# A change to a kernel

A Trainium2 kernel in Tile. Each change is traced through the code before it is run; then its result is given, and at the end why.

## The inputs

From the reference program:

~~~python
D_MODEL = 2048
BATCH = 1
SEQ = 512
DEPTH = 2
CHUNK = 64
Q_BLOCK = 128
MIX_WIDTH = D_MODEL
DIFF_WIDTH = MIX_WIDTH // 2
MLA_WIDTH = MIX_WIDTH - DIFF_WIDTH
DIFF_HEAD_DIM = 64
DIFF_HEADS = DIFF_WIDTH // (2 * DIFF_HEAD_DIM)
MLA_V_DIM = 128
MLA_HEADS = MLA_WIDTH // MLA_V_DIM
MLA_NOPE = 128
MLA_ROPE = 64
MLA_Q_LORA = 512
MLA_KV_LORA = 256
ROPE_BASE = 10000.0
REL_BUCKETS = 32
REL_MAX_DIST = 128
N_BIAS_HEADS = 2 * DIFF_HEADS
EPS = 1e-6
NEG = -1e30
SPLIT_SIZES = (
    DIFF_HEADS * 2 * DIFF_HEAD_DIM,
    DIFF_HEADS * 2 * DIFF_HEAD_DIM,
    DIFF_HEADS * 2 * DIFF_HEAD_DIM,
    MLA_Q_LORA,
    MLA_KV_LORA,
    MLA_ROPE,
    MIX_WIDTH,
)
IN_WIDTH = sum(SPLIT_SIZES)
kernel_name = 'hybrid_diffattn_mla_chunk_causal'
_drawn_inputs = setup_inputs
def setup_inputs(seed: int = 0) -> dict:
    key = jax.random.key(seed)
    ks = jax.random.split(key, 12)
    def nrm(k, shape, s):
        return jax.random.normal(k, shape, jnp.float32) * s
    return {
        'x': nrm(ks[0], (BATCH, SEQ, D_MODEL), 1.0),
        'norm_g': 1.0 + nrm(ks[1], (DEPTH, D_MODEL), 0.02),
        'w_in': nrm(ks[2], (DEPTH, D_MODEL, IN_WIDTH), D_MODEL ** -0.5),
        'diff_lambda': nrm(ks[3], (DEPTH, 4, DIFF_HEAD_DIM), 0.1),
        'diff_subln_g': 1.0 + nrm(ks[4], (DEPTH, 2 * DIFF_HEAD_DIM), 0.02),
        'mla_q_norm_g': 1.0 + nrm(ks[5], (DEPTH, MLA_Q_LORA), 0.02),
        'mla_w_q_b': nrm(ks[6], (DEPTH, MLA_Q_LORA, MLA_HEADS * (MLA_NOPE + MLA_ROPE)), MLA_Q_LORA ** -0.5),
        'mla_kv_norm_g': 1.0 + nrm(ks[7], (DEPTH, MLA_KV_LORA), 0.02),
        'mla_w_kv_b': nrm(ks[8], (DEPTH, MLA_KV_LORA, MLA_HEADS * (MLA_NOPE + MLA_V_DIM)), MLA_KV_LORA ** -0.5),
        'w_out': nrm(ks[9], (DEPTH, MIX_WIDTH, D_MODEL), MIX_WIDTH ** -0.5),
        'rel_bias': nrm(ks[10], (REL_BUCKETS, N_BIAS_HEADS), 0.2),
        'final_norm_g': 1.0 + nrm(ks[11], (D_MODEL,), 0.02),
    }
def setup_inputs(seed=0):
    import zlib
    import numpy as np
    out = dict(_drawn_inputs(seed))
    spreads = {}
    factors = {'norm_g': 3.033,
     'diff_lambda': 3.33,
     'diff_subln_g': 6.784,
     'mla_q_norm_g': 8.0,
     'mla_kv_norm_g': 8.0,
     'final_norm_g': 2.907}
    for name, (base, spread) in spreads.items():
        noise = np.random.default_rng([zlib.crc32(name.encode()), seed]).standard_normal(out[name].shape)
        drawn = base * np.exp(spread * noise) if base else spread * noise
        out[name] = __import__('jax').numpy.asarray(drawn.astype(out[name].dtype))
    for name, factor in factors.items():
        out[name] = (out[name] * factor).astype(out[name].dtype)
    return out
~~~

## The kernel

This version passes the check below.

~~~python
import math
from contextlib import ExitStack
import numpy as np
import concourse.bass as bass
import concourse.tile as tile
from concourse import mybir
from concourse._compat import with_exitstack
from concourse.masks import make_identity
F32 = mybir.dt.float32
F32R = mybir.dt.float32r
AF = mybir.ActivationFunctionType
ALU = mybir.AluOpType
AX = mybir.AxisListType
P = 128
S = 512
NSB = S // P
D = 2048
KD = D // P
DEPTH = 2
CHUNK = 64
DH = 64
HEADS = 8
NOPE = 128
ROPE = 64
QL = 512
KVL = 256
QH = NOPE + ROPE
BUCKETS = 32
MAX_DIST = 128
MAPS = 16
EPS = 1e-6
NEG = -1e30
LOW = -3.0e38
NVEC = 640
O_DQ, O_DK, O_DV, O_CQ, O_CKV, O_GATE = 0, 1024, 2048, 3072, 3584, 3904
RAW, BUFS = 2, 4
DLAG = (0, 1, 2, 3, 5)
MLAG = (0, 2, 3, 4)
PACE = 1.365
SQ_DVE = (0, 2)
EDGE = ((11, 13, 19, 21), (17, 23, 25, 28))
MIX_NORM = (-0.11, 0.63)
MIX_DIFF = (0.08, 1.0)
MIX_LAST = (0.05, 0.95)
MIX_LAT = (0.09, 0.97)
MIX_QR = (0.4, 1.0)
MIX_MLA = ((0.0, 1.0), (0.03, 1.0), (0.03, 1.0), (0.0, 1.0))
@with_exitstack
def tile_hybrid_trunk(ctx, tc, x, norm_g, w_in, diff_lambda, diff_subln_g, mla_q_norm_g,
                      mla_w_q_b, mla_kv_norm_g, mla_w_kv_b, w_out, rel_bias, final_norm_g,
                      onehot, cos2, sin1, out):
    nc = tc.nc
    x = x[0]
    out = out[0]
    sp = nc.sync
    def pool(name, bufs, space=None):
        kw = {} if space is None else {"space": space}
        return ctx.enter_context(tc.tile_pool(name=name, bufs=bufs, **kw))
    const = pool("const", 1)
    big = pool("big", 16)
    rawp = pool("raw", RAW)
    whip = pool("whi", BUFS)
    wlop = pool("wlo", BUFS)
    vp = pool("v", 2)
    smp = pool("sm", 4)
    ptp = pool("pt", 2)
    bip = pool("bias", 2)
    tp = pool("tmp", 4)
    op = pool("o", 2)
    stp = pool("st", 14)
    keep = pool("keep", 4)
    krp = pool("kr", 1)
    klp = pool("kl", 2)
    pj = pool("pj", 4, bass.MemoryType.PSUM)
    at = pool("at", 4, bass.MemoryType.PSUM)
    dr = pool("dr", 1, bass.MemoryType.DRAM)
    def B(shape, dtype, name):
        return big.tile(shape, dtype, tag="B", name=name)
    def T(name, pl=None, tag="T"):
        return (pl or tp).tile([P, 512], F32, tag=tag, name=name)
    def stat(name):
        return stp.tile([P, 8], F32, tag="st", name=name)
    def bank(name):
        return at.tile([P, 512], F32, tag="at", name=name)
    def acopy(out, in_, scale=1.0):
        nc.scalar.activation(out, in_, AF.Copy, scale=scale)
    units = []
    def add_unit(srcs, nk, w):
        units.append((srcs, nk, w))
        return len(units) - 1
    def in_units(l, cols, nk):
        w = sum(c for _, c in cols)
        ids = []
        for k0 in range(0, KD, nk):
            n = min(nk, KD - k0)
            srcs, off = [], 0
            for c0, cw in cols:
                srcs.append((off, cw, w_in[l, k0 * P:(k0 + n) * P, c0:c0 + cw].rearrange("(k p) c -> p k c", p=P)))
                off += cw
            ids.append((add_unit(srcs, n, w), k0, n))
        return ids
    def out_units(l, c, kbase):
        ids = []
        for k0 in range(0, 8, 2):
            r0 = (kbase + k0) * P
            src = w_out[l, r0:r0 + 2 * P, c * 512:(c + 1) * 512].rearrange("(k p) c -> p k c", p=P)
            ids.append((add_unit([(0, 512, src)], 2, 512), k0, 2))
        return ids
    def qr_units(l):
        ids = []
        for k0 in range(0, 4, 2):
            srcs = []
            for h in range(HEADS):
                c0 = h * QH + NOPE
                srcs.append((h * ROPE, ROPE, mla_w_q_b[l, k0 * P:(k0 + 2) * P, c0:c0 + ROPE].rearrange("(k p) c -> p k c", p=P)))
            ids.append((add_unit(srcs, 2, 512), k0, 2))
        return ids
    def qn_units(l, j):
        srcs = []
        for t in range(2):
            c0 = (2 * j + t) * QH
            srcs.append((t * NOPE, NOPE, mla_w_q_b[l, :, c0:c0 + NOPE].rearrange("(k p) c -> p k c", p=P)))
        return [(add_unit(srcs, 4, 256), 0, 4)]
    def kv_units(l, j):
        src = mla_w_kv_b[l, :, j * 512:(j + 1) * 512].rearrange("(k p) c -> p k c", p=P)
        return [(add_unit([(0, 512, src)], 2, 512), 0, 2)]
    plan = []
    for l in range(DEPTH):
        g = {}
        g["CQ"] = in_units(l, [(O_CQ, QL)], 2)
        for i in range(4):
            if i:
                g["G", i - 1] = in_units(l, [(O_GATE + (i - 1) * 256, 256)], 4)
            g["V", i] = in_units(l, [(O_DV + i * 256, 256)], 4)
            g["QK", i] = in_units(l, [(O_DQ + i * 256, 256), (O_DK + i * 256, 256)], 2)
        g["G", 3] = in_units(l, [(O_GATE + 3 * 256, 256)], 4)
        for c in range(2):
            g["GM", c] = in_units(l, [(O_GATE + 1024 + c * 512, 512)], 2)
        g["CKV"] = in_units(l, [(O_CKV, KVL + ROPE)], 3)
        g["OD", 0] = out_units(l, 0, 0)
        g["QR"] = qr_units(l)
        for j in range(4):
            g["QN", j] = qn_units(l, j)
            g["KV", j] = kv_units(l, j)
            if j:
                g["OD", j] = out_units(l, j, 0)
        for c in range(4):
            g["OM", c] = out_units(l, c, 8)
        plan.append(g)
    ring = {"dma": 0, "split": 0, "done": 0, "cur": 0}
    raws, splits, aside = {}, {}, []
    def emit_dma():
        u = ring["dma"]
        srcs, nk, w = units[u]
        raw = rawp.tile([P, 1024], F32, tag="raw", name="raw")
        view = raw[:, :nk * w].rearrange("p (k w) -> p k w", w=w)
        for off, cw, src in srcs:
            sp.dma_start(out=view[:, :, off:off + cw], in_=src)
        raws[u] = raw
        ring["dma"] += 1
        for _ in range(min(2, len(aside))):
            aside.pop(0)()
    def emit_split():
        u = ring["split"]
        _, nk, w = units[u]
        n = nk * w
        raw = raws.pop(u)
        hi = whip.tile([P, 1024], F32R, tag="whi", name="whi")
        lo = wlop.tile([P, 1024], F32R, tag="wlo", name="wlo")
        nc.scalar.activation(hi[:, :n], raw[:, :n], AF.Copy)
        nc.vector.tensor_tensor(lo[:, :n], raw[:, :n], hi[:, :n].bitcast(F32), op=ALU.subtract)
        splits[u] = (hi[:, :n].rearrange("p (k w) -> p k w", w=w), lo[:, :n].rearrange("p (k w) -> p k w", w=w))
        ring["split"] += 1
    def pump(ahead=2):
        while (ring["split"] < len(units) and ring["split"] - ring["done"] < BUFS
               and ring["split"] <= ring["cur"] + ahead and ring["split"] < ring["dma"]):
            emit_split()
            if ring["dma"] < len(units):
                emit_dma()
    def touch(u, ahead=2):
        ring["cur"] = max(ring["cur"], u)
        pump(ahead)
        return splits[u]
    def finish(u):
        splits.pop(u)
        ring["done"] += 1
    def group(ids, nb, mm, evac, order=None, ahead=2, cost=4):
        banks = {}
        left = {u: nb for u, _, _ in ids}
        seen = dict.fromkeys(range(nb), 0)
        kt = ids[-1][1] + ids[-1][2]
        if order is None:
            order = [(i, b) for i in range(len(ids)) for b in range(nb)]
        def piece(i, b):
            u, k0, n = ids[i]
            hi, lo = touch(u, ahead)
            if b not in banks:
                banks[b] = pj.tile([P, 512], F32, tag="pj", name="pj")
            for k in range(n):
                mm(banks[b], b, hi, lo, k, k0 + k, seen[b] == 0, seen[b] == kt - 1)
                seen[b] += 1
            left[u] -= 1
            if left[u] == 0:
                finish(u)
            if seen[b] == kt:
                evac(b, banks.pop(b))
        return [(ids[i][2] * cost, lambda i=i, b=b: piece(i, b)) for i, b in order]
    def mm3(dst, w, xx, stat_w, first, last):
        (whi, wlo), (xhi, xlo) = w, xx
        if stat_w:
            trio = ((whi, xhi), (whi, xlo), (wlo, xhi))
        else:
            trio = ((xhi, whi), (xlo, whi), (xhi, wlo))
        for t, (a, b) in enumerate(trio):
            nc.tensor.matmul(dst, lhsT=a, rhs=b, start=first and t == 0, stop=last and t == 2)
    def mm_T(act):
        def mm(bk, b, hi, lo, k, kb, first, last):
            c = slice(b * P, (b + 1) * P)
            mm3(bk, (hi[:, k, c], lo[:, k, c]), act(kb), True, first, last)
        return mm
    def mm_S(act, w):
        def mm(bk, b, hi, lo, k, kb, first, last):
            c = slice(b * P, (b + 1) * P)
            ahi, alo = act(kb)
            mm3(bk[:, :w], (hi[:, k, :w], lo[:, k, :w]), (ahi[:, c], alo[:, c]), False, first, last)
        return mm
    later, credit = [], [0.0]
    def run_later(c):
        credit[0] = min(credit[0] + c, 16.0) if later else 0.0
        while later and credit[0] >= later[0][0] * PACE:
            w, it = later.pop(0)
            credit[0] -= w * PACE
            it()
    def flush_later():
        while later:
            later.pop(0)[1]()
    def mix(pieces, items, span=(0.0, 1.0)):
        total = sum(c for c, _ in pieces)
        share = total * (span[1] - span[0]) / max(1e-9, sum(c for c, _ in items))
        items, t, due = list(items), 0.0, total * span[0]
        for c, pc in pieces:
            pc()
            run_later(c)
            t += c
            while items and due + items[0][0] * share * 0.5 <= t:
                w, it = items.pop(0)
                due += w * share
                it()
        for _, it in items:
            it()
    def even(fns):
        return [(1, f) for f in fns]
    def mix_at(pieces, timed):
        timed = list(timed)
        for i, (c, pc) in enumerate(pieces):
            pc()
            run_later(c)
            while timed and timed[0][0] <= i + 1:
                timed.pop(0)[1]()
        return [(n - len(pieces), it) for n, it in timed]
    def pe_t(dst, src):
        nc.tensor.transpose(dst, src, ident)
    def rsqrt(dst, src, n, inv):
        nc.vector.tensor_scalar(out=src, in0=src, scalar1=inv, scalar2=EPS, op0=ALU.mult, op1=ALU.add)
        nc.gpsimd.tensor_tensor(dst, src, mhalf[:, :n], op=ALU.pow)
    with tc.manual_schedule():
        ident = const.tile([P, P], F32, name="ident")
        make_identity(nc, ident)
        mhalf = const.tile([P, 8], F32, name="mhalf")
        nc.gpsimd.memset(mhalf, -0.5)
        xs = {}
        def load_x(src, sb, c):
            if c not in xs:
                xs[c] = B([P, NSB, 512], F32, "xs")
            sp.dma_start(out=xs[c][:, sb, :], in_=src[sb * P:(sb + 1) * P, c * 512:(c + 1) * 512])
        for q in range(4):
            load_x(x, 0, q)
        gsrc = T("gsrc")[:46, :P]
        sp.dma_start(out=gsrc[0:32], in_=norm_g.rearrange("l (k p) -> (l k) p", p=P))
        sp.dma_start(out=gsrc[32:40], in_=mla_q_norm_g.rearrange("l (k p) -> (l k) p", p=P))
        sp.dma_start(out=gsrc[40:44], in_=mla_kv_norm_g.rearrange("l (k p) -> (l k) p", p=P))
        sp.dma_start(out=gsrc[44:46], in_=diff_subln_g)
        emit_dma()
        emit_dma()
        for q in range(4):
            load_x(x, 1, q)
        cosT = const.tile([P, NSB, ROPE], F32, name="cosT")
        sinT = const.tile([P, NSB, ROPE // 2], F32, name="sinT")
        dlam = B([P, DEPTH, 2, 2, DH], F32, "dlam")
        relo = big.tile([BUCKETS, NVEC + MAPS], F32, tag="B", name="oneh")
        oneh, relb = relo[:, :NVEC], relo[:, NVEC:]
        def load_small():
            sp.dma_start(out=relb, in_=rel_bias)
            sp.dma_start(out=oneh, in_=onehot)
            sp.dma_start(out=cosT, in_=cos2.rearrange("(b p) c -> p b c", p=P))
            sp.dma_start(out=sinT, in_=sin1.rearrange("(b p) c -> p b c", p=P))
            sp.dma_start(
                out=dlam.rearrange("p l a b d -> p (l a b d)"),
                in_=diff_lambda.rearrange("l a d -> (l a d)").unsqueeze(0).to_broadcast([P, DEPTH * 4 * DH]),
            )
        gcol = const.tile([P, 46], F32, name="gcol")
        gsub = const.tile([P, DEPTH], F32, name="gsub")
        def setup_gains():
            bk = bank("gbk")
            nc.tensor.transpose(bk[:, :46], gsrc, ident[:46, :46])
            nc.vector.tensor_copy(gcol, bk[:, :46])
            for l in range(DEPTH):
                lam_init = 0.8 - 0.6 * math.exp(-0.3 * l)
                nc.vector.tensor_scalar(out=gsub[:, l:l + 1], in0=gcol[:, 44 + l:45 + l], scalar1=1.0 - lam_init, scalar2=None, op0=ALU.mult)
        def g_norm(l, kb):
            return gcol[:, l * KD + kb:l * KD + kb + 1]
        def g_q(l, kb):
            return gcol[:, 32 + l * 4 + kb:33 + l * 4 + kb]
        def g_kv(l, kb):
            return gcol[:, 40 + l * 2 + kb:41 + l * 2 + kb]
        neglam = const.tile([P, DEPTH], F32, name="neglam")
        def setup_lambda():
            prod = T("lamprod")
            pv = prod[:, :DEPTH * 2 * DH].rearrange("p (l a d) -> p l a d", l=DEPTH, a=2)
            nc.vector.tensor_tensor(pv, dlam[:, :, :, 0, :], dlam[:, :, :, 1, :], op=ALU.mult)
            ls = stat("lams")
            nc.vector.tensor_reduce(out=ls[:, 0:4].rearrange("p (l a) -> p l a", l=DEPTH), in_=pv, op=ALU.add, axis=AX.X)
            nc.scalar.activation(ls[:, 0:4], ls[:, 0:4], AF.Exp)
            for l in range(DEPTH):
                lam_init = 0.8 - 0.6 * math.exp(-0.3 * l)
                nc.vector.scalar_tensor_tensor(
                    out=neglam[:, l:l + 1], in0=ls[:, 2 * l + 1:2 * l + 2], scalar=lam_init,
                    in1=ls[:, 2 * l:2 * l + 1], op0=ALU.subtract, op1=ALU.subtract)
        btab = dr.tile([MAPS, P, NVEC + 1], F32, name="btab")
        vecd = dr.tile([MAPS, NVEC], F32, name="vecd")
        def setup_bias():
            vec = big.tile([MAPS, NVEC], F32, tag="B", name="vec")
            for c0, cw in ((0, 512), (512, NVEC - 512)):
                bk = bank("bvec")
                nc.tensor.matmul(bk[:MAPS, :cw], lhsT=relb, rhs=oneh[:, c0:c0 + cw], start=True, stop=True)
                nc.vector.tensor_copy(vec[:, c0:c0 + cw], bk[:MAPS, :cw])
            sp.dma_start(out=vecd, in_=vec)
            for m in range(MAPS):
                aside.append(lambda m=m: sp.dma_start(out=btab[m, :, 0:NVEC],
                                                      in_=vecd[m].unsqueeze(0).to_broadcast([P, NVEC])))
        def load_bias(h):
            bt = bip.tile([P, 2, 512], F32, tag="bias", name="bt")
            sp.dma_start(out=bt, in_=bass.AP(
                tensor=btab.tensor, offset=btab.offset + 2 * h * P * (NVEC + 1) + P - 1,
                ap=[[NVEC, P], [P * (NVEC + 1), 2], [1, 512]]))
            nc.gpsimd.memset(bt[0:CHUNK, :, 512 - CHUNK:512], NEG)
            return bt
        hT = {}
        def sumsq(ss, col, src, on_dve=False):
            junk = T("junk")
            if on_dve:
                nc.vector.tensor_tensor_reduce(out=junk, in0=src, in1=src, op0=ALU.mult, op1=ALU.add,
                                               scale=1.0, scalar=0.0, accum_out=ss[:, col:col + 1])
            else:
                nc.scalar.activation(junk, src, AF.Square, accum_out=ss[:, col:col + 1])
        def norm_stats(ss):
            tot = stat("tot")
            nc.vector.tensor_reduce(out=tot[:, 0:1], in_=ss[:, 0:4], op=ALU.add, axis=AX.X)
            rs = stat("rs")
            rsqrt(rs[:, 0:1], tot[:, 0:1], 1, 1.0 / D)
            return rs
        def norm_items(l, sb, rs, part):
            bks = {}
            def a(q):
                if sb == 0:
                    hT[l, 0, q] = B([P, 4, S], F32R, "hThi")
                    hT[l, 1, q] = B([P, 4, S], F32R, "hTlo")
                xn = T("xn")
                acopy(xn, xs[q][:, sb, :], scale=rs["rs"][:, 0:1])
                bks[q] = bank("nT")
                for k in range(4):
                    pe_t(bks[q][:, k * P:(k + 1) * P], xn[:, k * P:(k + 1) * P])
                if sb == NSB - 1:
                    xs.pop(q)
            def hl(q):
                return tuple(hT[l, t, q][:, :, sb * P:(sb + 1) * P] for t in range(2))
            def b(q):
                bk = bks.pop(q)
                t = T("nt")
                bks[q] = t.rearrange("p (k s) -> p k s", k=4)
                g4 = gcol[:, l * KD + 4 * q:l * KD + 4 * q + 4].unsqueeze(2).to_broadcast([P, 4, P])
                nc.vector.tensor_tensor(bks[q], bk.rearrange("p (k s) -> p k s", k=4), g4, op=ALU.mult)
                acopy(hl(q)[0], bks[q])
            def c(q):
                hv, lv = hl(q)
                nc.vector.tensor_tensor(lv, bks.pop(q), hv.bitcast(F32), op=ALU.subtract)
            return [lambda f=f, q=q: f(2 * part + q) for f in (a, b, c) for q in range(2)]
        def act_h(l):
            return lambda kb: (hT[l, 0, kb // 4][:, kb % 4, :], hT[l, 1, kb // 4][:, kb % 4, :])
        def transpose_p(qb, st_):
            w = (qb + 1) * P
            bk = bank("pT")
            for kb in range(qb + 1):
                pe_t(bk[:, kb * P:(kb + 1) * P], st_["p"][:, kb * P:(kb + 1) * P])
            st_["pt"] = T("pt", ptp, "pt")
            acopy(st_["pt"][:, :w], bk[:, :w])
        def half(m):
            return slice(m * DH, (m + 1) * DH)
        def split_stack(bk, dst, scale=1.0):
            for m in range(2):
                acopy(dst[half(m), m, :], bk[half(m)], scale=scale)
            for m in range(2):
                nc.vector.scalar_tensor_tensor(
                    out=dst[half(1 - m), m, :], in0=bk[half(m)], scalar=scale, in1=dst[half(m), m, :].bitcast(F32),
                    op0=ALU.mult, op1=ALU.subtract)
        def mm_stack(dst, q, khi, klo, m, first):
            nc.tensor.matmul(dst, lhsT=q[:, m], rhs=khi, start=first, stop=False)
            nc.tensor.matmul(dst, lhsT=q[:, m], rhs=klo, start=False, stop=True)
        def diff_scores(l, hd, qb, bt, st_):
            w = (qb + 1) * P
            mx, sm = stat("mx"), stat("sum")
            s = []
            for m in range(2):
                bk = bank("sc")
                mm_stack(bk[:, :w], hd["qk"][:, 0, :, qb * P:(qb + 1) * P], hd["qk"][:, 1, m, :w], hd["kl"][:, m, :w], m, True)
                sm_t = T("s", smp, "sm")
                nc.vector.tensor_tensor_reduce(
                    out=sm_t[:, :w], in0=bk[:, :w], in1=bt[:, m, 512 - w:512], op0=ALU.add, op1=ALU.max,
                    scale=1.0, scalar=LOW, accum_out=mx[:, m:m + 1])
                s.append(sm_t)
            nc.vector.tensor_scalar(out=mx[:, 2:4], in0=mx[:, 0:2], scalar1=-1.0, scalar2=None, op0=ALU.mult)
            for m in range(2):
                nc.scalar.activation(s[m][:, :w], s[m][:, :w], AF.Exp, bias=mx[:, 2 + m:3 + m], accum_out=sm[:, m:m + 1])
            nc.vector.reciprocal(sm[:, 2:4], sm[:, 0:2])
            nc.vector.scalar_tensor_tensor(out=sm[:, 4:5], in0=sm[:, 3:4], scalar=neglam[:, l:l + 1], in1=sm[:, 0:1],
                                           op0=ALU.mult, op1=ALU.mult)
            nc.vector.scalar_tensor_tensor(out=s[0][:, :w], in0=s[1][:, :w], scalar=sm[:, 4:5], in1=s[0][:, :w],
                                           op0=ALU.mult, op1=ALU.add)
            st_["p"], st_["rc"] = s[0], sm[:, 2:3]
        def mla_scores(qk, par, j, rope, qb, st_):
            w = (qb + 1) * P
            scale = QH ** -0.5
            mx, sm = stat("mx"), stat("sum")
            bk = bank("sc")
            q = slice(qb * P, (qb + 1) * P)
            nc.tensor.matmul(bk[:, :w], lhsT=qk[:, par, q], rhs=qk[:, 2 + par, :w], start=True, stop=False)
            mm_stack(bk[:, :w], rope["q", j // 2][:, j % 2, :, q], rope["k"][:, 0, :w], rope["k"][:, 1, :w], par, False)
            nc.vector.memset(bk[0:CHUNK, w - CHUNK:w], NEG)
            nc.vector.tensor_reduce(out=mx[:, 0:1], in_=bk[:, :w], op=ALU.max, axis=AX.X)
            nc.vector.tensor_scalar(out=mx[:, 1:2], in0=mx[:, 0:1], scalar1=-scale, scalar2=None, op0=ALU.mult)
            s = T("s", smp, "sm")
            nc.scalar.activation(s[:, :w], bk[:, :w], AF.Exp, bias=mx[:, 1:2], scale=scale, accum_out=sm[:, 0:1])
            nc.vector.reciprocal(sm[:, 1:2], sm[:, 0:1])
            nc.vector.tensor_scalar(out=s[:, :w], in0=s[:, :w], scalar1=sm[:, 1:2], scalar2=None, op0=ALU.mult)
            st_["p"] = s
        def pipeline(slots, lag):
            steps = []
            for t in range(len(slots) + lag[-1]):
                fns = [slots[t - d][k] for k, d in enumerate(lag) if 0 <= t - d < len(slots) and k < len(slots[t - d])]
                if fns:
                    w = 2 + t % NSB if t < len(slots) else 2
                    steps += [(w / len(fns), f) for f in fns]
            return steps
        biases = {}
        def diff_items(l, i, qk, v, gate):
            slots = []
            for hp in range(2):
                h = 2 * i + hp
                o_ = {}
                for qb in range(NSB):
                    st_ = {}
                    def a(hp=hp, h=h, qb=qb, st_=st_, o_=o_):
                        if qb == 0:
                            if h not in biases:
                                biases[h] = load_bias(h)
                            o_["o"] = T("o", op, "o")
                            o_["ssq"] = stat("ssq")
                            o_["bt"] = biases.pop(h)
                        if qb == 1 and hp == 0:
                            biases[h + 1] = load_bias(h + 1)
                        diff_scores(l, qk[hp], qb, o_["bt"], st_)
                        if qb == NSB - 1:
                            qk.pop(hp)
                    def b(qb=qb, st_=st_):
                        transpose_p(qb, st_)
                    def c(hp=hp, qb=qb, o_=o_, st_=st_):
                        bk = bank("ov")
                        for kb in range(qb + 1):
                            nc.tensor.matmul(bk[:, :P], lhsT=st_["pt"][:, kb * P:(kb + 1) * P],
                                             rhs=v["t"][:, kb, hp * P:(hp + 1) * P], start=kb == 0, stop=kb == qb)
                        acopy(o_["o"][:, qb * P:(qb + 1) * P], bk[:, :P], scale=st_["rc"])
                        nc.scalar.activation(bk[:, :P], bk[:, :P], AF.Square, scale=st_["rc"],
                                             accum_out=o_["ssq"][:, qb:qb + 1])
                    slot = [a, b, c]
                    if qb == NSB - 1:
                        def d1(o_=o_):
                            rs = stat("ors")
                            rsqrt(rs[:, 0:4], o_["ssq"][:, 0:4], 4, 1.0 / (2 * DH))
                            o3 = o_["o"].rearrange("p (b d) -> p b d", b=NSB)
                            nc.vector.tensor_tensor(o3, o3, rs[:, 0:4].unsqueeze(2).to_broadcast([P, NSB, P]), op=ALU.mult)
                        def d2(h=h, o_=o_):
                            bk = bank("oT")
                            for b in range(NSB):
                                pe_t(bk[:, b * P:(b + 1) * P], o_["o"][:, b * P:(b + 1) * P])
                            y = gate(h)
                            nc.vector.scalar_tensor_tensor(out=y, in0=bk, scalar=gsub[:, l:l + 1], in1=y, op0=ALU.mult, op1=ALU.mult)
                        slot += [d1, d2]
                    slots.append(slot)
            return pipeline(slots, DLAG)
        def mla_items(l, j, qk, v, gate, rope):
            slots = []
            for hp in range(2):
                h = 2 * j + hp
                o_ = {}
                for qb in range(NSB):
                    st_ = {}
                    def a(hp=hp, qb=qb, st_=st_):
                        mla_scores(qk["t"], hp, j, rope, qb, st_)
                        if hp == 1 and qb == NSB - 1:
                            qk.pop("t")
                            if j % 2:
                                rope.pop(("q", j // 2))
                    def b(qb=qb, st_=st_):
                        transpose_p(qb, st_)
                    def c(hp=hp, qb=qb, o_=o_, st_=st_):
                        if qb == 0:
                            o_["bk"] = bank("oT")
                        for kb in range(qb + 1):
                            nc.tensor.matmul(o_["bk"][:, qb * P:(qb + 1) * P], lhsT=v["t"][:, kb, hp * P:(hp + 1) * P],
                                             rhs=st_["pt"][:, kb * P:(kb + 1) * P], start=kb == 0, stop=kb == qb)
                    slot = [a, b, c]
                    if qb == NSB - 1:
                        def d(h=h, o_=o_):
                            y = gate(h)
                            nc.vector.tensor_tensor(y, o_.pop("bk"), y, op=ALU.mult)
                        slot.append(d)
                    slots.append(slot)
            return pipeline(slots, MLAG)
        def split_pair(src, dst):
            acopy(dst[:, 0], src)
            nc.vector.tensor_tensor(dst[:, 1], src, dst[:, 0].bitcast(F32), op=ALU.subtract)
        x1 = dr.tile([S, D], F32, name="x1")
        boundary = []
        for l in range(DEPTH):
            g = plan[l]
            ah = act_h(l)
            cqr, ckr = {}, {}
            def evac_cq(b, bk, cqr=cqr):
                if "t" not in cqr:
                    cqr["t"] = B([P, NSB, QL], F32, "cq")
                (nc.vector.tensor_copy if b % 2 else acopy)(cqr["t"][:, b, :], bk)
            def evac_ckv(b, bk, ckr=ckr):
                if "t" not in ckr:
                    ckr["t"] = B([P, NSB, KVL + ROPE], F32, "ckv")
                (nc.vector.tensor_copy if b % 2 else acopy)(ckr["t"][:, b, :], bk[:, :KVL + ROPE])
            nu = len(g["CQ"])
            if l == 0:
                order = [(i, b) for b in range(NSB) for i in range(4)]
                order += [(i, b) for i in range(4, nu) for b in range(NSB)]
                pieces = group(g["CQ"], NSB, mm_S(ah, QL), evac_cq, order, ahead=1)
                def first_stats(sb, rs):
                    ss = stat("ss")
                    for q in range(4):
                        sumsq(ss, q, xs[q][:, sb, :], q in SQ_DVE)
                    rs["rs"] = norm_stats(ss)
                rss = [{} for _ in range(NSB)]
                first_stats(0, rss[0])
                items = norm_items(0, 0, rss[0], 0)
                items[2:2] = [lambda: touch(g["CQ"][0][0], 0), lambda: [load_x(x, 2, q) for q in range(4)]]
                items.insert(0, setup_gains)
                for it in items:
                    it()
                first_stats(1, rss[1])
                items = [lambda: [load_x(x, 3, q) for q in range(4)], load_small]
                for sb in range(1, NSB):
                    items += norm_items(0, sb, rss[sb], 0)
                    if sb + 1 < NSB:
                        items.insert(-2, lambda sb=sb: first_stats(sb + 1, rss[sb + 1]))
                items = even(items)
                for sb in range(NSB):
                    items += [(0.8, it) for it in norm_items(0, sb, rss[sb], 1)]
                items += even([setup_lambda, setup_bias])
                mix(pieces, items, MIX_NORM)
            else:
                order = [(i, b) for pr in ((0, 1), (2, 3)) for i in range(4) for b in pr]
                order += [(i, b) for i in range(4, nu) for b in range(NSB)]
                pieces = group(g["CQ"], NSB, mm_S(ah, QL), evac_cq, order)
                mix_at(pieces, boundary)
            gates = {}
            waiting = {}
            def gate_page(h, gates=gates):
                t = gates.get(h // 4)
                if t is None:
                    t = gates[h // 4] = B([P, 4, S], F32, "gate")
                return t[:, h % 4, :]
            def gate_y(h, gate_page=gate_page, waiting=waiting):
                while waiting.get(h):
                    later.pop(0)[1]()
                return gate_page(h)
            def evac_gate(h0, gate_page=gate_page, waiting=waiting):
                def evac(b, bk):
                    while len(later) > 9:
                        later.pop(0)[1]()
                    pg = gate_page(h0 + b)
                    e = T("ge")
                    nc.scalar.activation(e, bk, AF.Exp, scale=-1.0)
                    acopy(pg, bk)
                    waiting[h0 + b] = 3
                    def recip(c):
                        waiting[h0 + b] -= 1
                        nc.vector.tensor_scalar(out=e[:, c], in0=e[:, c], scalar1=1.0, scalar2=None, op0=ALU.add)
                        nc.vector.reciprocal(e[:, c], e[:, c])
                    def mul():
                        waiting[h0 + b] -= 1
                        nc.vector.tensor_tensor(pg, pg, e, op=ALU.mult)
                    later.extend([(11, lambda: recip(slice(0, 256))), (11, lambda: recip(slice(256, 512))), (4, mul)])
                return evac
            pend = []
            for i in range(4):
                qk, v = {}, {}
                def evac_qk(b, bk, qk=qk):
                    if b < 2:
                        qk[b] = {"qk": B([P, 2, 2, S], F32R, "qk")}
                        split_stack(bk, qk[b]["qk"][:, 0], DH ** -0.5)
                        return
                    hd = qk[b - 2]
                    hd["kl"] = klp.tile([P, 2, S], F32R, tag="kl", name="kl")
                    k = hd["qk"][:, 1]
                    for m in range(2):
                        acopy(k[half(m), m], bk[half(m)])
                    for m in range(2):
                        acopy(k[half(1 - m), m], bk[half(m)])
                        for n in (m, 1 - m):
                            nc.vector.tensor_tensor(hd["kl"][half(n), m], bk[half(m)], k[half(m), m].bitcast(F32), op=ALU.subtract)
                def evac_v(b, bk, v=v):
                    if "t" not in v:
                        v["t"] = vp.tile([P, NSB, 256], F32, tag="v", name="v")
                    (nc.vector.tensor_copy if b % 2 else acopy)(v["t"][:, b, :], bk[:, :256])
                pieces = []
                if i:
                    pieces += group(g["G", i - 1], 2, mm_T(ah), evac_gate(2 * i - 2))
                pieces += group(g["V", i], NSB, mm_S(ah, 256), evac_v, cost=2)
                pieces += group(g["QK", i], 4, mm_T(ah), evac_qk)
                mix(pieces, pend, MIX_DIFF)
                pend = diff_items(l, i, qk, v, gate_y)
            yd, ym = {}, {}
            def split_y(j, y, h0, gates=gates):
                def item():
                    y[j] = B([P, 2, 2, S], F32R, "yhl")
                    h = h0 + 2 * j
                    split_pair(gates[h // 4][:, h % 4:h % 4 + 2, :], y[j])
                return item
            pieces = group(g["G", 3], 2, mm_T(ah), evac_gate(6))
            for c in range(2):
                pieces += group(g["GM", c], 4, mm_T(ah), evac_gate(8 + 4 * c))
            pieces += group(g["CKV"], NSB, mm_S(ah, KVL + ROPE), evac_ckv, cost=2.6)
            pend += [(2, split_y(0, yd, 0)), (2, split_y(1, yd, 0))]
            mix(pieces, pend, MIX_LAST)
            flush_later()
            gates.pop(0)
            split_y(2, yd, 0)()
            split_y(3, yd, 0)()
            gates.pop(1)
            def load_xc(c, src=x if l == 0 else x1):
                for sb in range(NSB):
                    load_x(src, sb, c)
            load_xc(0)
            def act_y(y):
                return lambda kb: (y[kb // 2][:, 0, kb % 2, :], y[kb // 2][:, 1, kb % 2, :])
            def evac_acc(c):
                def evac(b, bk):
                    a = xs[c][:, b, :]
                    nc.vector.tensor_tensor(a, bk, a, op=ALU.add)
                return evac
            rope, cT = {}, {}
            def lat_stats(l=l, cT=cT, cqr=cqr, ckr=ckr):
                ss = stat("css")
                for sb in range(NSB):
                    sumsq(ss, sb, cqr["t"][:, sb, :])
                    junk = T("junk")
                    nc.scalar.activation(junk[:, :KVL], ckr["t"][:, sb, :KVL], AF.Square, accum_out=ss[:, 4 + sb:5 + sb])
                rs = stat("crs")
                nc.vector.tensor_scalar(out=ss[:, 0:4], in0=ss[:, 0:4], scalar1=1.0 / QL, scalar2=EPS, op0=ALU.mult, op1=ALU.add)
                nc.vector.tensor_scalar(out=ss[:, 4:8], in0=ss[:, 4:8], scalar1=1.0 / KVL, scalar2=EPS, op0=ALU.mult, op1=ALU.add)
                nc.gpsimd.tensor_tensor(rs, ss, mhalf, op=ALU.pow)
                cT["rs"] = rs
                kr4 = ckr["t"][:, :, KVL:KVL + ROPE]
                a, bb, o2 = T("ra"), T("rb"), T("ro")
                a3 = a[:, :NSB * ROPE].rearrange("p (b c) -> p b c", b=NSB)
                b3 = bb[:, :NSB * ROPE].rearrange("p (b c) -> p b c", b=NSB)
                o4 = o2.rearrange("p (b t c) -> p b t c", b=NSB, t=2)
                hf = ROPE // 2
                nc.vector.tensor_tensor(a3, kr4, cosT, op=ALU.mult)
                nc.vector.tensor_tensor(b3[:, :, 0:hf], kr4[:, :, hf:], sinT, op=ALU.mult)
                nc.vector.tensor_tensor(b3[:, :, hf:], kr4[:, :, 0:hf], sinT, op=ALU.mult)
                for t in range(2):
                    nc.vector.tensor_tensor(o4[:, :, t, 0:hf], a3[:, :, 0:hf], b3[:, :, 0:hf], op=ALU.subtract)
                    nc.vector.tensor_tensor(o4[:, :, t, hf:], a3[:, :, hf:], b3[:, :, hf:], op=ALU.add)
                cT["kr"] = o2
            def lat_scale(sb, cT=cT, cqr=cqr, ckr=ckr):
                acopy(cqr["t"][:, sb, :], cqr["t"][:, sb, :], scale=cT["rs"][:, sb:sb + 1])
                kv = ckr["t"][:, sb, :KVL]
                nc.vector.tensor_scalar(out=kv, in0=kv, scalar1=cT["rs"][:, 4 + sb:5 + sb], scalar2=None, op0=ALU.mult)
            def lat_kr(cT=cT, rope=rope):
                bk = bank("krT")
                for sb in range(NSB):
                    pe_t(bk[:, sb * P:(sb + 1) * P], cT["kr"][:, sb * P:(sb + 1) * P])
                rope["k"] = krp.tile([P, 2, S], F32R, tag="kr", name="krT")
                acopy(rope["k"][:, 0], bk)
                nc.vector.tensor_tensor(rope["k"][:, 1], bk, rope["k"][:, 0].bitcast(F32), op=ALU.subtract)
            def lat_T(r, l=l, cT=cT, cqr=cqr, ckr=ckr):
                bk = bank("cT")
                src = cqr["t"] if r < 4 else ckr["t"]
                rr = r % 4
                for sb in range(NSB):
                    pe_t(bk[:, sb * P:(sb + 1) * P], src[:, sb, rr * P:(rr + 1) * P])
                if r == 0:
                    cT["q", 0] = B([P, 4, S], F32R, "cqhi")
                    cT["q", 1] = B([P, 4, S], F32R, "cqlo")
                if r == 4:
                    cT["kv"] = B([P, 2, 2, S], F32R, "ckvhl")
                hi = cT["q", 0][:, rr, :] if r < 4 else cT["kv"][:, 0, rr, :]
                lo = cT["q", 1][:, rr, :] if r < 4 else cT["kv"][:, 1, rr, :]
                gg = g_q(l, rr) if r < 4 else g_kv(l, rr)
                acopy(hi, bk, scale=gg)
                nc.vector.scalar_tensor_tensor(out=lo, in0=bk, scalar=gg, in1=hi.bitcast(F32), op0=ALU.mult, op1=ALU.subtract)
            items = [lat_stats] + [lambda sb=sb: lat_scale(sb) for sb in range(NSB)]
            items += [lat_kr] + [lambda r=r: lat_T(r) for r in range(6)]
            mix(group(g["OD", 0], NSB, mm_S(act_y(yd), 512), evac_acc(0)), even(items), MIX_LAT)
            load_xc(1)
            cqr.clear()
            ckr.clear()
            act_cq = lambda kb, cT=cT: (cT["q", 0][:, kb, :], cT["q", 1][:, kb, :])
            act_kv = lambda kb, cT=cT: (cT["kv"][:, 0, kb, :], cT["kv"][:, 1, kb, :])
            qrr = {}
            def evac_qr(b, bk, qrr=qrr):
                if "t" not in qrr:
                    qrr["t"] = B([P, NSB, S], F32, "qrr")
                hf = ROPE // 2
                dst = qrr["t"][:, b, :].rearrange("p (h t c) -> p h t c", h=HEADS, t=2)
                src = bk.rearrange("p (h t c) -> p h t c", h=HEADS, t=2)
                a, bb = T("ra"), T("rb")
                av = a.rearrange("p (h c) -> p h c", h=HEADS)
                a4 = a.rearrange("p (h t c) -> p h t c", h=HEADS, t=2)
                b4 = bb.rearrange("p (h t c) -> p h t c", h=HEADS, t=2)
                cb = cosT[:, b, :].unsqueeze(1).to_broadcast([P, HEADS, ROPE])
                sb_ = sinT[:, b, :].unsqueeze(1).to_broadcast([P, HEADS, hf])
                nc.vector.tensor_tensor(av, bk.rearrange("p (h c) -> p h c", h=HEADS), cb, op=ALU.mult)
                nc.vector.tensor_tensor(b4[:, :, 0, :], src[:, :, 1, :], sb_, op=ALU.mult)
                nc.vector.tensor_tensor(b4[:, :, 1, :], src[:, :, 0, :], sb_, op=ALU.mult)
                nc.vector.tensor_tensor(dst[:, :, 0, :], a4[:, :, 0, :], b4[:, :, 0, :], op=ALU.subtract)
                nc.vector.tensor_tensor(dst[:, :, 1, :], a4[:, :, 1, :], b4[:, :, 1, :], op=ALU.add)
            def qr_T(pair, qrr=qrr, rope=rope):
                bk = bank("qrT")
                for sb in range(NSB):
                    pe_t(bk[:, sb * P:(sb + 1) * P], qrr["t"][:, sb, pair * P:(pair + 1) * P])
                if pair % 2 == 0:
                    rope["q", pair // 2] = B([P, 2, 2, S], F32R, "qrT")
                split_stack(bk, rope["q", pair // 2][:, pair % 2])
                if pair == 3:
                    qrr.clear()
            mix(group(g["QR"], NSB, mm_S(act_cq, 512), evac_qr), [])
            def mla_proj(j, qk, v):
                def evac_qn(b, bk):
                    if "t" not in qk:
                        qk["t"] = B([P, 4, S], F32, "qkm")
                    (nc.vector.tensor_copy if b % 2 else acopy)(qk["t"][:, b, :], bk)
                def mm_kv(bk, b, hi, lo, k, kb, first, last):
                    c = slice(b * 256, b * 256 + NOPE)
                    mm3(bk, (hi[:, k, c], lo[:, k, c]), act_kv(kb), True, first, last)
                def evac_kn(b, bk):
                    (nc.vector.tensor_copy if b % 2 else acopy)(qk["t"][:, 2 + b, :], bk)
                pieces = group(g["QN", j], 2, mm_T(act_cq), evac_qn)
                (u, _, _), = g["KV", j]
                banks = {}
                def kv_piece(b):
                    hi, lo = touch(u)
                    if b < 2:
                        bk = pj.tile([P, 512], F32, tag="pj", name="pj")
                        for k in range(2):
                            mm_kv(bk, b, hi, lo, k, k, k == 0, k == 1)
                        evac_kn(b, bk)
                        return
                    sb = b - 2
                    if sb % 2 == 0:
                        banks[0] = pj.tile([P, 512], F32, tag="pj", name="pj")
                    bk = banks[0][:, (sb % 2) * 256:(sb % 2) * 256 + 256].rearrange("p (h c) -> p h c", h=2)
                    for k in range(2):
                        ahi, alo = act_kv(k)
                        c = slice(sb * P, (sb + 1) * P)
                        w = tuple(t[:, k, :].rearrange("p (h c) -> p h c", h=2)[:, :, NOPE:] for t in (hi, lo))
                        mm3(bk, w, (ahi[:, c], alo[:, c]), False, k == 0, k == 1)
                    if sb == 3:
                        finish(u)
                    if "t" not in v:
                        v["t"] = vp.tile([P, NSB, 256], F32, tag="v", name="vm")
                    if sb % 2 == 1:
                        src = banks[0].rearrange("p (b c) -> p b c", b=2)
                        (nc.vector.tensor_copy if sb == 1 else acopy)(v["t"][:, sb - 1:sb + 1, :], src)
                return pieces + [(8 if b < 2 else 4, lambda b=b: kv_piece(b)) for b in range(6)]
            def out_pieces(key, y, evac, ahead=2):
                return group(g[key], NSB, mm_S(act_y(y), 512), evac, ahead=ahead)
            qkv = [({}, {}) for _ in range(4)]
            mix(mla_proj(0, *qkv[0]), even([lambda p=p: qr_T(p) for p in range(4)]), MIX_QR)
            gm = lambda h, gate_y=gate_y: gate_y(8 + h)
            pend = mla_items(l, 0, *qkv[0], gm, rope)
            for j in range(1, 4):
                pieces = mla_proj(j, *qkv[j]) + out_pieces(("OD", j), yd, evac_acc(j))
                if j == 3:
                    load_xc(3)
                    mix(pieces[:16], pend, MIX_MLA[2])
                    tail = pieces[16:]
                elif j == 2:
                    mix(pieces[:-8], pend, MIX_MLA[1])
                    load_xc(2)
                    mix(pieces[-8:], [])
                else:
                    mix(pieces, pend, MIX_MLA[0])
                pend = mla_items(l, j, *qkv[j], gm, rope)
            ss_acc, fg = {}, {}
            if l + 1 == DEPTH:
                fg["t"] = B([P, D], F32, "fg")
                sp.dma_start(out=fg["t"], in_=final_norm_g.unsqueeze(0).to_broadcast([P, D]))
            def evac_om(c, l=l, ss_acc=ss_acc, fg=fg):
                def evac(b, bk):
                    a = xs[c][:, b, :]
                    nc.vector.tensor_tensor(a, bk, a, op=ALU.add)
                    if c == 0:
                        ss_acc[b] = keep.tile([P, 8], F32, tag="ssx", name="ssx")
                    sumsq(ss_acc[b], c, a)
                    if l + 1 < DEPTH:
                        if b == NSB - 1:
                            sp.dma_start(out=x1[:, c * 512:(c + 1) * 512].rearrange("(b p) c -> p b c", p=P), in_=xs[c])
                    else:
                        nc.vector.tensor_tensor(a, a, fg["t"][:, c * 512:(c + 1) * 512], op=ALU.mult)
                return evac
            om0 = out_pieces(("OM", 0), ym, evac_om(0))
            for j in range(3):
                pend.insert(3 * j, (0.5, split_y(j, ym, 8)))
            mix(tail + om0[:8], pend, MIX_MLA[3])
            mix(om0[8:10], even([split_y(3, ym, 8)]))
            mix(om0[10:], [])
            for c in (1, 2):
                mix(out_pieces(("OM", c), ym, evac_om(c), 3), [])
            gates.clear()
            rss = [{} for _ in range(NSB)]
            def stats(sb, l=l, ss_acc=ss_acc, rss=rss):
                rss[sb]["rs"] = norm_stats(ss_acc[sb])
            if l + 1 < DEPTH:
                order = [(i, b) for pr in ((0, 1), (2, 3)) for i in range(4) for b in pr]
                pieces = group(g["OM", 3], NSB, mm_S(act_y(ym), 512), evac_om(3), order)
                timed = []
                for sb in range(NSB):
                    timed.append((7 + sb % 2 + 8 * (sb // 2), lambda sb=sb: stats(sb)))
                for part in range(2):
                    for sb in range(NSB):
                        timed += [(EDGE[part][sb] + n // 3, it) for n, it in enumerate(norm_items(l + 1, sb, rss[sb], part))]
                timed.sort(key=lambda z: z[0])
                boundary = mix_at(pieces, timed)
            else:
                order = [(i, b) for i in range(4) for b in (0, 1)] + [(i, b) for b in (2, 3) for i in range(4)]
                pieces = group(g["OM", 3], NSB, mm_S(act_y(ym), 512), evac_om(3), order, ahead=3)
                def final(sb, rss=rss):
                    for q in range(4):
                        c = slice(q * 512, (q + 1) * 512)
                        v = xs[q][:, sb, :]
                        rs = rss[sb]["rs"][:, 0:1]
                        if q % 2:
                            acopy(v, v, scale=rs)
                        else:
                            nc.vector.tensor_scalar(out=v, in0=v, scalar1=rs, scalar2=None, op0=ALU.mult)
                        sp.dma_start(out=out[sb * P:(sb + 1) * P, c], in_=v)
                timed = []
                for sb in range(NSB):
                    t = max(4 * sb + 4, 7 + sb)
                    timed.append((t, lambda sb=sb: stats(sb)))
                    timed.append((t + 2, lambda sb=sb: final(sb)))
                for _, it in mix_at(pieces, sorted(timed, key=lambda z: z[0])):
                    it()
def bucket_table():
    rel = np.arange(NVEC) - (S - 1)
    nb = BUCKETS // 2
    exact = nb // 2
    n = np.abs(rel)
    nf = np.maximum(n, 1).astype(np.float32)
    ratio = np.log(nf / np.float32(exact)) / np.float32(math.log(MAX_DIST / exact)) * np.float32(nb - exact)
    large = np.minimum(exact + ratio.astype(np.int32), nb - 1)
    bucket = (rel > 0) * nb + np.where(n < exact, n, large)
    return (np.arange(BUCKETS)[:, None] == bucket[None, :]).astype(np.float32)
def rope_tables():
    pos = np.arange(S, dtype=np.float32)
    inv = np.float32(10000.0) ** (-np.arange(0, ROPE, 2, dtype=np.float32) / np.float32(ROPE))
    ang = pos[:, None] * inv.astype(np.float32)[None, :]
    cos, sin = np.cos(ang).astype(np.float32), np.sin(ang).astype(np.float32)
    return np.concatenate([cos, cos], axis=1), sin
_INS = ['x', 'norm_g', 'w_in', 'diff_lambda', 'diff_subln_g', 'mla_q_norm_g', 'mla_w_q_b',
        'mla_kv_norm_g', 'mla_w_kv_b', 'w_out', 'rel_bias', 'final_norm_g']
def kernel(**inputs):
    import concourse.bacc as bacc
    from concourse.bass_utils import run_bass_kernel_spmd as run
    nc = bacc.Bacc("TRN2", target_bir_lowering=False, num_devices=1, dynamic_dma_scratch_size=1024)
    arrays = {f"in_{n}": np.ascontiguousarray(inputs[n]) for n in _INS}
    arrays["c_onehot"] = bucket_table()
    arrays["c_cos"], arrays["c_sin"] = rope_tables()
    args = [nc.dram_tensor(n, a.shape, mybir.dt.from_np(a.dtype), kind="ExternalInput").ap() for n, a in arrays.items()]
    shape = inputs["x"].shape
    args.append(nc.dram_tensor("out_0", shape, F32, kind="ExternalOutput").ap())
    with tile.TileContext(nc) as tc:
        tile_hybrid_trunk(tc, *args)
    r = run(nc, [arrays], core_ids=[0])
    return np.asarray(r.results[0]["out_0"])
~~~

## The check

Each version is built for the chip and then run in the instruction-level simulator with its race detector on. The run must end, and the outputs must be finite and agree with the reference within bounds. A version can fail by a data race, a semaphore race, a deadlock, NaN or inf, wrong values, a read of memory that it has not written, or a refusal by the build. The simulator fills memory that was never written with NaN and refuses most reads of bytes that still belong to an earlier tile. Tile gives a tile its slot at its first write; tiles of one tag take their slots in the order in which the code first writes them, while other ready work may be reordered; a deadlock over slots is found when the kernel is built. The race detector takes semaphore waits and drains, with what follows from them, as order. Queue order serves between TensorE's matmuls and transposes, except in the row-tile case below; on another engine it does not order a compute instruction's write after an earlier compute instruction's read, whatever the distance. It also counts as data races, when nothing orders them, two engines on one PSUM bank and 32-partition quadrant, reads included; two matmuls from different row tiles of one tiling mode into one bank and quadrant; and two Pool instructions in which different Q7 cores both read or both write the same 16 partitions, the cores being counted from each operand's start partition. A wait on an engine's compute instruction covers its earlier compute instructions. Most reads of SBUF or PSUM bytes last written under another tensor's name are refused, padding included.

## Change 1, to the kernel above

~~~diff
--- before.py
+++ after.py
@@ -39,7 +39,7 @@
 PACE = 1.365
 SQ_DVE = (0, 2)
 EDGE = ((11, 13, 19, 21), (17, 23, 25, 28))
-MIX_NORM = (-0.11, 0.63)
+MIX_NORM = (0.0, 0.55)
 MIX_DIFF = (0.08, 1.0)
 MIX_LAST = (0.05, 0.95)
 MIX_LAT = (0.09, 0.97)
@@ -160,7 +160,7 @@
         ring["dma"] += 1
         for _ in range(min(2, len(aside))):
             aside.pop(0)()
-    def emit_split():
+    def emit_split(hold=None):
         u = ring["split"]
         _, nk, w = units[u]
         n = nk * w
@@ -168,7 +168,12 @@
         hi = whip.tile([P, 1024], F32R, tag="whi", name="whi")
         lo = wlop.tile([P, 1024], F32R, tag="wlo", name="wlo")
         nc.scalar.activation(hi[:, :n], raw[:, :n], AF.Copy)
-        nc.vector.tensor_tensor(lo[:, :n], raw[:, :n], hi[:, :n].bitcast(F32), op=ALU.subtract)
+        def low():
+            nc.vector.tensor_tensor(lo[:, :n], raw[:, :n], hi[:, :n].bitcast(F32), op=ALU.subtract)
+        if hold is None:
+            low()
+        else:
+            hold.append(low)
         splits[u] = (hi[:, :n].rearrange("p (k w) -> p k w", w=w), lo[:, :n].rearrange("p (k w) -> p k w", w=w))
         ring["split"] += 1
     def pump(ahead=2):
@@ -555,18 +560,43 @@
                     rs["rs"] = norm_stats(ss)
                 rss = [{} for _ in range(NSB)]
                 first_stats(0, rss[0])
-                items = norm_items(0, 0, rss[0], 0)
-                items[2:2] = [lambda: touch(g["CQ"][0][0], 0), lambda: [load_x(x, 2, q) for q in range(4)]]
-                items.insert(0, setup_gains)
-                for it in items:
-                    it()
+                setup_gains()
+                held = []
+                halves = [norm_items(0, sb, rss[sb], 0) for sb in range(NSB)]
+                def do(items):
+                    for it in items:
+                        it()
+                def nxt(n):
+                    do(pc for _, pc in pieces[:n])
+                    del pieces[:n]
+                do(halves[0][:2])
+                emit_split()
+                emit_dma()
+                emit_split(held)
+                do(halves[0][2:])
+                do(held)
+                for q in range(4):
+                    load_x(x, 2, q)
+                emit_dma()
+                nxt(1)
                 first_stats(1, rss[1])
-                items = [lambda: [load_x(x, 3, q) for q in range(4)], load_small]
-                for sb in range(1, NSB):
-                    items += norm_items(0, sb, rss[sb], 0)
-                    if sb + 1 < NSB:
-                        items.insert(-2, lambda sb=sb: first_stats(sb + 1, rss[sb + 1]))
-                items = even(items)
+                for q in range(4):
+                    load_x(x, 3, q)
+                nxt(1)
+                do(halves[1][:2])
+                first_stats(2, rss[2])
+                nxt(1)
+                do(halves[1][2:])
+                load_small()
+                do(halves[2][:2])
+                nxt(2)
+                first_stats(3, rss[3])
+                do(halves[2][2:])
+                nxt(2)
+                do(halves[3][:2])
+                nxt(2)
+                do(halves[3][2:])
+                items = []
                 for sb in range(NSB):
                     items += [(0.8, it) for it in norm_items(0, sb, rss[sb], 1)]
                 items += even([setup_lambda, setup_bias])
~~~

### Trace

**1. Hunks.**
- `MIX_NORM` goes from (-0.11, 0.63) to (0.0, 0.55). It sets when norm items fall between the layer 0 CQ pieces.
- `emit_split(hold=None)` can defer the VectorE write of `lo` (tags whi, wlo, raw).
- The layer 0 start becomes a hand-written sequence. It splits units 0 and 1, places half 0 of the norm items of all four row blocks, and runs 9 CQ pieces through `nxt`. Only the part 1 items, `setup_lambda` and `setup_bias` stay for `mix`. Touched are, among others, tags T, st, at, pj, raw and B (`xs`, `hT`).

**2. Deferred `lo`.** Does anything read unit 1's `lo`, or overwrite its raw tile, before `low()` runs? `emit_dma` ran twice in the prologue, so dma=2. `emit_split()` takes u=0, then `emit_dma()` loads u=2 into the raw slot of u=0, after both readers of that slot were traced. `emit_split(held)` takes u=1 and writes `hi`. No other wlo tile is written before `do(held)`, so slot order holds. The following `emit_dma()` (u=3) needs the slot of u=1, whose readers are `hi` and `low`, both traced already. The first matmul is in `nxt(1)`, after `do(held)`. The closure binds this call's own `lo`, `raw`, `hi` and `n`. The deferral is closed by the position of `do(held)`.

**3. Ring in the first pieces.** With split=2, done=0, dma=4:
- Piece (0,0): `touch(0,1)` gives 2 <= 0+1, false, so nothing is emitted.
- Piece (1,0): cur=1, 2 <= 2, so u=2 is split and u=4 loaded.
- Piece (2,0): u=3 is split and u=5 loaded.
- Piece (3,0): 4-0 < 4 is false, so it stops.

All four units are resident when read. Unit 0 finishes at piece (0,3), which releases a slot for unit 4. No cycle appears.

**4. Tags T and at.** Could a tile wait for a later instruction in its own queue? `a(0)`, `a(1)` write two `xn`, whose transposes are issued inside `a`, and two banks. `b(0)`, `b(1)` write two `nt`, released by `c`. `first_stats(2)` falls between `halves[1][:2]` and its `b` items: its four junk tiles need only `xn` slots already transposed, and the two banks stay held out of four. The same holds for `first_stats(3)` inside half 2. `gsrc` is released by `setup_gains`, ahead of the first `xn`. No slot deadlock is found.

**5. The nine hand-placed pieces.** The order starts (0,0),(1,0),(2,0),(3,0),(0,1),(1,1),(2,1),(3,1),(0,2). Units 0 to 3 need kb 0 to 7, hence q 0 and 1, which is part 0.
- b=0 pieces follow `halves[0][2:]`.
- (3,0),(0,1) follow `halves[1][2:]`.
- (1,1),(2,1) and (3,1),(0,2) follow `halves[2][2:]`.

`rss[1]`, `rss[2]` and `rss[3]` are each filled before the `a` that reads them. `xs.pop(0)` and `xs.pop(1)` happen at row block 3, after `first_stats(3)`. The `load_x` calls for rows 2 and 3 precede their statistics. The hand-placed part has its operands.

**6. What `mix` has left.** CQ has 8 units and 4 banks, 32 pieces of cost 2·4 = 8. Nine are gone, so 23 remain and total = 184. The first seven are (1,2),(2,2),(3,2),(0,3),(1,3),(2,3),(3,3); they need part 0, and `halves[3][2:]` is done. Then come (4,0),(4,1),(4,2),(4,3), which need kb 8 and 9: q=2, part 1.

Item weights are 24·0.8 + 2 = 21.2. So share = 184·0.55/21.2 = 4.774, and one norm item takes 3.819. Items start at due = 0. With m items done, the next one is issued when 3.819m + 1.909 <= t.

**7. Do part 1 items precede their readers?**
- Before (4,0), seven pieces are done, t=56: m up to 14 passes, so 15 items. Row block 0 needs 6. Fine.
- Before (4,1), t=64: 17 items, 12 needed.
- Before (4,2), t=72: 19 items, 18 needed. Fine.
- Before (4,3), ten pieces are done, t=80: m=20 gives 78.29 <= 80, m=21 gives 82.11 > 80. So 21 items are done.

Items 19 to 24 belong to row block 3, in the order a(2), a(3), b(2), b(3), c(2), c(3). Item 21 is b(2), which writes the hi part. The lo part of q=2 is written by `c(2)`, item 23, due at 3.819·22 + 1.909 = 85.9. That is after the piece.

**8. Check of the count on the passing code.** There total = 256, weights are 22 + 19.2 + 2 = 43.2, share = 256·0.74/43.2 = 4.385, and start = -28.16. `c(2)` of row block 3 is due at -28.16 + 4.385·(22 + 17.6 + 0.4) = 147.2. Piece (4,3) comes after 19 pieces, t=152, so the old order just held. The method agrees with a passing version, and the new constants miss by about 6 units of cost.

**9. What piece (4,3) reads.** `mm_S` takes `ahi, alo = act(kb)` with kb=8 and `alo[:, 384:512]` from `hT[0, 1, 2]`. `mm3` uses `xlo` as lhsT in its second product. `hT[0, 1, 2]` exists in the dictionary from row block 0, and columns 0:384 were written by earlier `c(2)` calls, so no Python error intervenes. Columns 384:512 have no writer before this matmul in code order. Dependency tracking can only make the later `c(2)` write wait for this read; it cannot supply the value. Hence no race, but an unwritten operand.

**10. What lies in those bytes.** Tag B has 16 slots. Four `xs`, `dlam`, `oneh` and four part 0 `hT` tiles make ten, leaving six never used; `xs` slots 0 and 1 may also be free by then. The lo tile therefore sits on never-written memory, or on bytes of an old `xs` tile. Either way the read is of data this tile never received. If such a read were let through, NaN from never-written memory would follow into the `cq` bank.

**11. Remaining places.** Piece (5,3) starts at t=112, past c(3) at 89.7, so only (4,3) is short. `setup_bias` and `setup_lambda` run later in the same mix and are used much later.

**12. Weighing.** The split deferral, ring, slots and hand-placed pieces all close. The new span, total and item list together put `c(2)` of row block 3 behind its reader on every schedule, since the code order is fixed. The forecast is a read of unwritten (or another tile's) memory in the layer 0 CQ matmul, with NaN as the neighbouring way of its being reported.

Verdict before the run: it reads memory that it has not written, or goes out of bounds (chance of passing: 4 in 100).

### Result

The version read memory that it had not written, or went out of bounds.

~~~text
RuntimeError: Attempt to read data for sbuf tensor hTlo_402 (id: 83) accessed memory that's uninitialized
~~~

## Trying a fix

Step 7 found this fault: the message's `hTlo` is the q=2 lo tile of step 9, read by piece (4,3) before `c(2)` of row block 3, item 23. A repair must bring 18·share to at most 80; the new `MIX_NORM` end sets that for all items.

~~~diff
--- before.py
+++ after.py
@@ -40,5 +40,5 @@
 SQ_DVE = (0, 2)
 EDGE = ((11, 13, 19, 21), (17, 23, 25, 28))
-MIX_NORM = (0.0, 0.55)
+MIX_NORM = (0.0, 0.5)
 MIX_DIFF = (0.08, 1.0)
 MIX_LAST = (0.05, 0.95)
~~~

With 0.5 the share is 184·0.5/21.2 = 4.340, so `c(2)` of row block 3 is due at 78.11, inside the t=80 reached before piece (4,3). `c(3)` at 81.6 is needed only from unit 6. Norm items only move earlier, each still behind its own statistics, and their tile order is unchanged, so slots should hold. The remaining risk is a second fault in the hand-placed start, hidden until now; the ring and tag counts speak against one. Chance of passing: 91 in 100.

The patched version passed the check.

The run bears out that ending the span at 0.5 puts the write ahead of its reader; it does not test other constants or piece counts, and the patched version was not run on a chip. The patch cures the fault, by a margin of 1.89 units of cost. The bound on 18·share is what a span that starts at 0 needs; it is not the only repair, since an earlier start also brings the due time down. It gives up part of the changed `MIX_NORM` span, pacing the later items closer together. `mix` itself still ties no item to its reader.

## Why change 1 failed

The rule comes from the code: while pieces remain, `mix` places an item only once `due + items[0][0] * share * 0.5 <= t`, with no check that a piece's operands are written. Before the change the span, the total and the item list together put `c(2)` of row block 3 at 147.2, inside the t=152 reached before piece (4,3); nothing enforced that order.

A chip would be harmed (not run): the code issues the matmul before the write, so it would multiply by whatever SBUF held.

The trace in hindsight. The cause was reached. Steps 6 and 7 decided it, and step 8's recount of the old constants holds.

In step 7 the thresholds "Row block 0 needs 6", "12 needed" and "18 needed" should be 5, 11 and 17, because a unit 4 piece reads only q=2 and `c(2)` is the fifth of six items. This changes no verdict there.

Step 10 left open never-written bytes or an old `xs` tile; the message settles it as uninitialized. Whether NaN would follow was not run, because the read was refused first. No step rested on left-out lines.

To carry over. When the pieces or items that `mix` paces by total cost change, or its span constants move, recompute the due time of each operand's last producer item against the first piece that reads it, for every row block.
